# Gated state-space and convolution block with squared-ReLU feed-forward and RMS normalization

A Trainium2 kernel in Tile, and a series of changes to it. Each change is traced through the code, then its result is given.

The kernel splits float32 weights and activations into F32R high and low parts and forms each weight-matrix product with three TensorE matmuls that accumulate in PSUM. After the state-space and convolution branches are gated, merged and projected, four row blocks of `w1` are computed plainly. The rest of `w1` goes in 14 groups and `w2`, except two slabs, in 12, each a scheme of seven products in `seven` and `last_product`. The callback `after(i)` of `seven` advances the preparation of the group's own weights and the next group's. Raw weights and weight sums share the six slots of `wpool` (tag "w"), while most operands live in `apool`, `late` and `tpool`. Data dependencies and the release of slots order the engines, so the order in which tiles of one tag are first written decides whether a slot is available.

## The inputs

The reference program's inputs, by name, type and shape:

~~~text
x: float32 [1, 1024, 1024]
norm_mix_g: float32 [1, 1024]
w_in: float32 [1, 1024, 5632]
b_in: float32 [1, 5632]
lam_re: float32 [1, 32, 64]
lam_im: float32 [1, 32, 64]
log_dt: float32 [1, 32]
ssm_b_re: float32 [1, 32, 64, 16]
ssm_b_im: float32 [1, 32, 64, 16]
ssm_c_re: float32 [1, 32, 16, 64]
ssm_c_im: float32 [1, 32, 16, 64]
ssm_d: float32 [1, 512]
w_glu_a: float32 [1, 512, 1024]
w_glu_b: float32 [1, 512, 1024]
conv_w: float32 [1, 3, 1024]
conv_b: float32 [1, 1024]
w_conv_out: float32 [1, 1024, 1024]
w_out: float32 [1, 1024, 1024]
norm_mlp_g: float32 [1, 1024]
w_ff1: float32 [1, 1024, 4096]
w_ff2: float32 [1, 4096, 1024]
norm_final_g: float32 [1024]
~~~

## The kernel

This version passes the check below. Parts that the changes do not touch are left out, as marked.

~~~python
import math
from contextlib import ExitStack
import concourse.bass as bass
import concourse.tile as tile
from concourse import mybir
from concourse._compat import with_exitstack
from concourse.masks import make_identity
F32 = mybir.dt.float32
F32R = mybir.dt.float32r
I32 = mybir.dt.int32
AF = mybir.ActivationFunctionType
ALU = mybir.AluOpType
P = 128
D = 1024
S = 1024
HALF = 512
EPS = 1e-6
MAGIC = 12582912.0
NQ = 16
CH = 4
NC = S // CH
DFF = 4096
N_PLAIN = 4
N_GROUP = (32 - N_PLAIN) // 2
FIRST_PLAIN = 32 - N_PLAIN
N_CHUNK = 3
LAST = 256
PREPARE = 20.0
N_WARM = 9
BESIDE = {"u": 0.4, "val": 0.62, "cg": 0.25, "bg": 0.38, "co": 0.28, "gs": 0.5, "gc": 0.5, "glu": 0.3}
C_LRE, C_LIM, C_LDT, C_DSK, C_BIN, C_G1, C_G2, C_GF, C_CW, C_CB = 0, 16, 32, 48, 64, 108, 116, 124, 132, 156
N_PAR = 164
X_OF = {"P1": "B11", "P5": "t1", "P2": "B21", "P6": "n2", "P3": "B22", "P7": "t3", "P4": "t4"}
@with_exitstack
def block_kernel(ctx, tc, x_t, par, ssm, w_u, win, wco, wglu, wo, w1, w2, out):
    nc = tc.nc
    V, A, G, T = nc.vector, nc.scalar, nc.gpsimd, nc.tensor
    cpool = ctx.enter_context(tc.tile_pool(name="cpool", bufs=1))
    wpool = ctx.enter_context(tc.tile_pool(name="wpool", bufs=6))
    tpool = ctx.enter_context(tc.tile_pool(name="tpool", bufs=6))
    apool = ctx.enter_context(tc.tile_pool(name="apool", bufs=34))
    psum_ctx = ctx.enter_context(ExitStack())
    psum = psum_ctx.enter_context(tc.tile_pool(name="psum", bufs=8, space=bass.MemoryType.PSUM))
    def unit(name, dt=F32):
        return apool.tile([P, S], dt, tag="u", name=name)
    def half(name, dt=F32):
        return tpool.tile([P, HALF], dt, tag="t", name=name)
    def bank(name):
        return psum.tile([P, HALF], F32, tag="b", name=name)
    HS = [slice(0, HALF), slice(HALF, S)]
    pt = cpool.tile([P, N_PAR], F32, name="pt")
    ident = cpool.tile([P, P], F32, name="ident")
    ones32 = cpool.tile([P, P], F32, name="ones32")
    mhalf = cpool.tile([P, P], F32R, name="mhalf")
    def col(c):
        return pt[:, c:c + 1]
    stream = []
    raws, parts = {}, {}
    def w_load(n):
        if n < len(stream) and n not in raws:
            r = wpool.tile([P, 8, P], F32, tag="w", name=f"wr{n}")
            nc.sync.dma_start(r, stream[n])
            raws[n] = r
    def w_split(n):
        if n < len(stream):
            r = raws.pop(n)
            hi = wpool.tile([P, 8, P], F32R, tag="w", name=f"wh{n}")
            lo = wpool.tile([P, 8, P], F32R, tag="w", name=f"wl{n}")
            A.activation(hi, r, AF.Copy)
            V.tensor_sub(lo, r, hi.bitcast(F32))
            parts[n] = (hi, lo)
    beside = []
    clock = {"pe": 0.0, "credit": 0.0, "job": None}
    def start(gen):
        beside.append([gen, 0.0])
    def draw():
        moved = True
        while moved and clock["credit"] > 0:
            moved = False
            for item in list(beside):
# ... lines 81 to 84 left out
                if took is None:
                    beside.remove(item)
                elif took < 0:
                    item[1] = clock["pe"] - took
                else:
                    clock["credit"] -= took
        clock["credit"] = min(clock["credit"], 1.0)
    def drain():
        while beside:
            clock["pe"] += 1.0
            clock["credit"] = 1.0
            draw()
    def products(ps, w, idx, xs, cols, start=True, stop=True):
        wh, wl = w
        n = len(idx)
        for i, (j, (xh, xl)) in enumerate(zip(idx, xs)):
            T.matmul(ps, wh[:, j, :], xh[:, cols], start=start and i == 0, stop=False)
            T.matmul(ps, wh[:, j, :], xl[:, cols], start=False, stop=False)
            T.matmul(ps, wl[:, j, :], xh[:, cols], start=False, stop=stop and i == n - 1)
            t = 3 * 0.216 * (cols.stop - cols.start) / HALF
            clock["pe"] += t
            clock["credit"] += BESIDE.get(clock["job"], 0.0) * t
            if i % 4 == 3 or i == n - 1:
                draw()
    conv_out_after = {2: 0, 4: 1, 6: 2}
    order = [("u", 3)]
    for i in range(8):
# ... lines 112 to 115 left out
        order += [("cg", i), ("bg", i)]
    order += [("gs", 0), ("co", 3, 0), ("co", 3, 1)]
    order += [("gc", i) for i in range(8)]
    order += [("gs", i) for i in range(1, 8)]
    order += [("glu", i) for i in range(8)]
    base = {"u": 0, "bg": 4, "cg": 12, "val": 20, "gs": 28, "gc": 36}
    for job in order:
        k = job[0]
        if k in base:
            stream.append(win[base[k] + job[1]])
        elif k == "co":
            stream.append(wco[2 * job[1] + job[2]])
        else:
# ... lines 129 to 137 left out
    for k in range(8):
        if k in (0, 1) or k % 2 == 0:
# ... lines 140 to 143 left out
            for i in range(n):
                w0[k + i] = (w, i * 3 * P)
            nc.sync.dma_start(w[0].rearrange("p (k m) -> p k m", k=n), w_u[:, k:k + n, :])
        t = unit(f"xr{k}")
        if k == 0:
            nc.sync.dma_start(pt, par)
            for h in range(2):
                nc.sync.dma_start(t[:, HS[h]], x_t[0:P, HS[h]])
        else:
            nc.sync.dma_start(t, x_t[k * P:(k + 1) * P, :])
        xr.append(t)
    for n in range(2):
        w_load(n)
    cvs = ctx.enter_context(ExitStack())
    spool = cvs.enter_context(tc.tile_pool(name="spool", bufs=1))
    swork = cvs.enter_context(tc.tile_pool(name="swork", bufs=12))
    xg = []
    sq = unit("sq")
    def add_square(k):
        if k == 0:
            A.activation(sq, xr[k], AF.Square)
        else:
            A.activation(xr[k], xr[k], AF.Square)
            V.tensor_add(sq, sq, xr[k])
    for k in range(8):
        xh, xl = unit(f"xh{k}", F32R), unit(f"xl{k}", F32R)
        (wr, wh, wl), o = w0[k]
        if o == 0:
            A.activation(wh, wr, AF.Copy)
            V.tensor_sub(wl, wr, wh.bitcast(F32))
        for c in HS if k == 0 else [slice(0, S)]:
            A.activation(xh[:, c], xr[k][:, c], AF.Copy, scale=col(C_G1 + k))
            V.scalar_tensor_tensor(
                xl[:, c], xr[k][:, c], col(C_G1 + k), xh[:, c].bitcast(F32), op0=ALU.mult, op1=ALU.subtract
# ... lines 178 to 182 left out
    U = [None] * 4
    ut = [None] * 4
    def evac_u(b, ps):
        ut[b] = unit(f"ut{b}")
        for h in range(2):
            V.tensor_mul(ut[b][:, HS[h]], ps[h], rstd[:, HS[h]])
# ... lines 189 to 204 left out
    def sp(name, w=NQ):
        if name not in names:
            if name in ("th", "tl", "mags"):
                names[name] = spool.tile([P, w], F32, name=f"sp_{name}")
            else:
                o = scratch["used"]
                scratch["used"] = o + w
                names[name] = scratch["t"][:, o:o + w]
        return names[name]
    bc_raw = spool.tile([P, 4, NQ, 16], F32, name="bc_raw")
    bbr = spool.tile([P, NQ, 16], F32, name="bbr")
    bbi = spool.tile([P, NQ, 16], F32, name="bbi")
    asc_r = spool.tile([P, NQ, 5], F32, name="asc_r")
    asc_i = spool.tile([P, NQ, 5], F32, name="asc_i")
    dsc_r = spool.tile([P, NQ, 4], F32, name="dsc_r")
    dsc_i = spool.tile([P, NQ, 4], F32, name="dsc_i")
    iota = spool.tile([P, NC], F32, name="iota")
    Bk = spool.tile([P, 2, 2, P], F32, name="Bk")
    Vk2 = [spool.tile([P, 2, 2, 160], F32, name=f"Vk{i}") for i in range(2)]
    Mk2 = [spool.tile([P, 2, P], F32, name=f"Mk{i}") for i in range(2)]
    WT = spool.tile([P, 2, 2, P], F32, name="WT")
    def rint(dst, src):
        V.tensor_scalar(dst, src, MAGIC, MAGIC, op0=ALU.add, op1=ALU.subtract)
    class E:
        tensor_scalar = G.tensor_scalar
        tensor_copy = G.tensor_copy
        def scalar_tensor_tensor(out, a, scalar, b, op0, op1):
            t = sp("product", 2 * NQ)[:, :out.shape[1]]
            G.tensor_scalar(t, a, scalar, None, op0=op0)
            G.tensor_tensor(out, t, b, op=op1)
        def tensor_mul(out, a, b):
            G.tensor_tensor(out, a, b, op=ALU.mult)
        def tensor_add(out, a, b):
            G.tensor_tensor(out, a, b, op=ALU.add)
        def tensor_sub(out, a, b):
            G.tensor_tensor(out, a, b, op=ALU.subtract)
        def rint(out, a):
            G.tensor_scalar(out, a, MAGIC, MAGIC, op0=ALU.add, op1=ALU.subtract)
    def exp_into(dst, src, w, nm):
        x, k, r, p, k1 = (sp(f"e{nm}{i}", w) for i in range(5))
        i1, i2 = (sp(f"e{nm}{i}", w).bitcast(I32) for i in (5, 6))
        E.tensor_scalar(x, src, -104.0, 89.0, op0=ALU.max, op1=ALU.min)
        E.tensor_scalar(k, x, 1.4426950408889634, None, op0=ALU.mult)
        E.rint(k, k)
# ... lines 249 to 260 left out
    def ssm_params():
        scratch["t"] = unit("scratch")
        nc.sync.dma_start(bc_raw, ssm.rearrange("p (f q c) -> p f q c", f=4, q=NQ))
        ii = unit("iota_i").bitcast(I32)[:, :NC]
        G.iota(ii, pattern=[[1, NC]], base=0, channel_multiplier=0)
# ... lines 266 to 386 left out
    def sh(name):
        return swork.tile([P, HALF], F32, tag="sh", name=name)
    def u_of(qq):
        return U[qq // 4][:, qq % 4, :]
    def ssm_step(s):
# ... lines 392 to 440 left out
        for i in range(2):
            for r in range(2):
                T.matmul(
                    psk[:32, i * P:(i + 1) * P], Bk[:, i, r, 96:128], Vk[:, i, r, 0:P], start=r == 0, stop=r == 1
                )
        A.activation(WT.rearrange("p a r m -> p (a r m)"), pst, AF.Copy)
        pk = psk[:32, :2 * P].rearrange("p (a m) -> p a m", a=2)
        for m in range(4):
            A.activation(Mk[32 * m:32 * m + 32, :, 32 * m:], pk[:, :, :P - 32 * m], AF.Copy)
        yield -4.0
        pr, pi = bank(f"psxr{s}"), bank(f"psxi{s}")
# ... lines 452 to 510 left out
    def inv_rms(ps, sums, nm):
# ... lines 512 to 526 left out
        if n <= 2:
# ... lines 528 to 535 left out
            return
        hi = t[:, 32:32 + n].bitcast(F32R)
        V.tensor_copy(hi, y)
        V.tensor_sub(z, y, hi.bitcast(F32))
        ds = []
        for i, src in enumerate((hi.bitcast(F32), z)):
            d = half(f"{nm}d{i}", F32R)[:, :w]
            V.tensor_mul(
                d.rearrange("p (j t) -> p j t", j=n),
                ident.unsqueeze(1).to_broadcast([P, n, P]),
                src.unsqueeze(2).to_broadcast([P, n, P]),
            )
            ds.append(d)
# ... lines 549 to 557 left out
    for k in range(8):
# ... lines 559 to 564 left out
        if k == 7:
            for h in range(2):
                next(steps[h])
                A.activation(rstd[:, HS[h]], psr[h], AF.Copy)
        for h in range(2):
            for e in range(3):
# ... lines 571 to 580 left out
    def ssm_z():
        for b in range(4):
            zt = late.tile([P, S], F32, tag="l", name=f"zt{b}")
            zv = zt.rearrange("p (c j) -> p j c", j=CH)
            for q in range(4):
                for j in range(CH):
                    o, i = zv[32 * q:32 * q + 32, j, :], U[b][32 * j:32 * j + 32, q, :]
                    if (q + j) % 2:
                        A.activation(o, i, AF.Copy, scale=0.5)
                    else:
                        V.tensor_scalar(o, i, 0.5, None, op0=ALU.mult)
                yield 0.4
            zh = late.tile([P, S], F32R, tag="l", name=f"zh{b}")
            zl = late.tile([P, S], F32R, tag="l", name=f"zl{b}")
            yield -2.0
            A.activation(zh, zt, AF.Copy)
            yield -2.0
            V.tensor_sub(zl, zt, zh.bitcast(F32))
            zz[b] = (zh, zl)
            yield 1.1
    vg = [None] * 8
    Y = [None] * 8
    gs = [None] * 8
    merged = [None] * 8
    cur = {}
    late = None
    h = [None] * 8
    wo_w = []
    dram = ctx.enter_context(tc.tile_pool(name="dram", bufs=1, space=bass.MemoryType.DRAM))
    hd = [dram.tile([P, S], F32, tag=f"hd{i}", name=f"hd{i}") for i in range(8)]
    h2d = {i: dram.tile([P, S], F32, tag=f"h2d{i}", name=f"h2d{i}") for i in range(8 * N_CHUNK, DFF // P)}
    xd = {
        (q, nm): dram.tile([P, 4, HALF], F32, tag=f"xd{q}{nm}", name=f"xd{q}{nm}")
        for q in range(N_CHUNK) for nm in X_OF.values()
    }
    def load_x(i):
        h[i] = late.tile([P, S], F32, tag="l", name=f"h{i}")
        nc.sync.dma_start(h[i], x_t[i * P:(i + 1) * P, :])
    def wtile(nm):
        return wpool.tile([P, 8, P], F32R, tag="w", name=nm)
    def blocks8(nm):
        return unit(nm, F32R).rearrange("p (k m) -> p k m", k=8)
    def raw_load(src, nm):
        r = wpool.tile([P, 8, P], F32, tag="w", name=f"r{nm}")
        nc.sync.dma_start(r, src)
        return r
    def cut(r, nm, mk):
        hi, lo = mk(f"h{nm}"), mk(f"l{nm}")
        A.activation(hi, r, AF.Copy)
        V.tensor_sub(lo, r, hi.bitcast(F32))
        return hi, lo
    wo_raw = {}
    def wo_load(i):
        if i < 8:
            r = unit(f"rwo{i}").rearrange("p (k m) -> p k m", k=8)
            nc.sync.dma_start(r, wo[i])
            wo_raw[i] = r
    def wo_cut(i):
        if i < 8:
            wo_w.append(cut(wo_raw.pop(i), f"wo{i}", blocks8))
    def in_proj(n):
        ps = [bank(f"ps{n}_{i}") for i in range(2)]
        for i in range(2):
            products(ps[i], parts[n], range(8), xg, HS[i])
        return ps
    for n in range(n_main):
        job = order[n]
        k, i = job[0], job[1]
        clock["job"] = k
        w_load(n + 2)
        w_split(n + 1)
        w_load(n + 3)
        w = parts.get(n)
        if k == "glu" and i >= 2:
            wo_load(i - 2)
            if i > 2:
                wo_cut(i - 3)
        if n == n_main - 1:
            for e in range(4):
                load_x(e)
        if k == "gs" and i == 1:
            drain()
            cvs.close()
            late = ctx.enter_context(tc.tile_pool(name="late", bufs=12))
            start(ssm_z())
        if k == "glu" and i == 0:
            drain()
        if k in base:
            ps = in_proj(n)
        elif k == "co":
            ps = []
            for ii in range(4):
                for hh in range(2):
# ... lines 674 to 676 left out
                    if i == 0:
                        if hh == 0:
                            Y[o] = unit(f"Y{o}")
                        A.activation(Y[o][:, HS[hh]], p, AF.Copy)
                    else:
                        V.tensor_add(Y[o][:, HS[hh]], p, Y[o][:, HS[hh]])
        elif k == "glu":
            ps = []
            for hh in range(2):
# ... lines 686 to 689 left out
        if k == "u":
            evac_u(i, ps)
            start(cut_u())
            start(ssm_step(0))
        elif k == "val":
            cur["v"] = []
            for hh in range(2):
# ... lines 697 to 700 left out
        elif k == "cg":
            vp = spool.tile([P, S + 2], F32, tag="vp", name=f"vp{i}")
# ... lines 703 to 711 left out
            for hh in range(2):
# ... lines 713 to 722 left out
                cur["o"].append(o)
        elif k == "bg":
            vh, vl = unit(f"vh{i}", F32R), unit(f"vl{i}", F32R)
            for hh in range(2):
# ... lines 727 to 731 left out
                )
                A.activation(vh[:, HS[hh]], t2, AF.Copy)
                V.tensor_sub(vl[:, HS[hh]], t2, vh[:, HS[hh]].bitcast(F32))
            vg[i] = (vh, vl)
        elif k in ("gs", "gc"):
            if k == "gs":
                gs[i] = unit(f"gs{i}")
            for hh in range(2):
                t = half(f"g1_{n}_{hh}")
                V.tensor_mul(t, ps[hh], rstd[:, HS[hh]])
                b = col(C_BIN + base[k] + i)
                if k == "gs":
                    A.activation(gs[i][:, HS[hh]], t, AF.Sigmoid, bias=b)
                else:
                    t2 = half(f"g2_{n}_{hh}")
                    A.activation(t2, t, AF.Sigmoid, bias=b)
                    V.tensor_mul(Y[i][:, HS[hh]], Y[i][:, HS[hh]], t2)
        elif k == "glu":
            mh, ml = unit(f"mh{i}", F32R), unit(f"ml{i}", F32R)
            for hh in range(2):
# ... lines 752 to 754 left out
                V.tensor_mul(t2, pa, t)
                V.tensor_mul(t2, t2, gs[i][:, HS[hh]])
                V.tensor_add(t2, t2, Y[i][:, HS[hh]])
                A.activation(mh[:, HS[hh]], t2, AF.Copy)
                V.tensor_sub(ml[:, HS[hh]], t2, mh[:, HS[hh]].bitcast(F32))
            merged[i] = (mh, ml)
# ... lines 761 to 782 left out
    def rms_steps(hh):
        c = HS[hh]
        p = bank(f"pr2{hh}")
        g = inv_rms(p, [ssum[:, c]], f"n{hh}")
        next(g)
        yield
        next(g)
        A.activation(r2[:, c], p, AF.Copy)
        yield
    xop = {}
    def put(name, kb, src):
        if (name, kb // 2) not in xop:
            xop[name, kb // 2] = [unit(f"x{q}{name}{kb // 2}", F32R) for q in "hl"]
        o = slice((kb % 2) * HALF, (kb % 2 + 1) * HALF)
        hi, lo = (t[:, o] for t in xop[name, kb // 2])
        A.activation(hi, src, AF.Copy)
        low.append((lo, src, hi))
        lows(2)
    low = []
    def lows(keep=0):
        while len(low) > keep:
            lo, src, hi = low.pop(0)
            V.tensor_sub(lo, src, hi.bitcast(F32))
    def operand(name, kb):
        o = slice((kb % 2) * HALF, (kb % 2 + 1) * HALF)
        return [t[:, o] for t in xop[name, kb // 2]]
    def normed(k, hh):
        c = HS[hh]
        V.scalar_tensor_tensor(h[k][:, c], h[k][:, c], col(C_G2 + k), r2[:, c], op0=ALU.mult, op1=ALU.mult)
        put(f"B{1 + k // 4}{1 + hh}", k % 4, h[k][:, c])
    rms = {}
    def during_second(i):
        if i == 0:
            rms[0] = rms_steps(0)
            next(rms[0])
        elif i == 1:
            next(rms[0])
        elif i < 6:
            for k in ((0, 1), (4, 5), (2, 3), (6, 7))[i - 2]:
                normed(k, 0)
# ... lines 823 to 827 left out
    def plain_cut(i):
        if i < N_PLAIN and len(plain_w) == i:
            mk = wtile if i < 2 else blocks8
            plain_w.append(cut(raw_load(w1[FIRST_PLAIN + i], f"p{i}"), f"p{i}", mk))
    def square_out(b, hh, r):
        f = half(f"f{b}_{hh}")
        V.tensor_mul(f, r, r)
        nc.gpsimd.dma_start(h2d[b][:, HS[hh]], f)
    def plain(b, hh, beside=None, mid=None):
        p = bank(f"pp{b}_{hh}")
        wh, wl = plain_w[b]
        for i, k in enumerate((0, 1, 4, 5, 2, 3, 6, 7)):
# ... lines 840 to 842 left out
            T.matmul(p, wl[:, k, :], xh, start=False, stop=i == 7)
            if i == 3 and mid:
                mid()
        if beside:
# ... lines 847 to 851 left out
    wo_half(1, during_second)
    def four(t):
        return t.rearrange("p (a k m) -> p a k m", a=2, k=4)
    def l4(nm):
        return four(late.tile([P, S], F32R, tag="l", name=nm))
    def u4(nm):
        return four(unit(nm, F32R))
    gw = {}
    def rows_of(g):
        if g < 2:
            return 8 * N_CHUNK + 2 * g, 8 * N_CHUNK + 2 * g + 1
        q, c = divmod(g - 2, 4)
        return 8 * q + c, 8 * q + 4 + c
    def group_load(g):
        if g >= N_GROUP + 4 * N_CHUNK:
            return
        if g < N_GROUP:
            srcs = [w1[b] for b in rows_of(g)]
        else:
            q, e = divmod(g - N_GROUP, 4)
            srcs = [w2[4 * (2 * q + a) + e] for a in range(2)]
        gw[g] = {"raw": [
            raw_load(src, f"g{g}_{j}").rearrange("p (a k) m -> p a k m", a=2) for j, src in enumerate(srcs)
        ]}
    def w_parts(g):
        (r0, r1), w = gw[g]["raw"], gw[g]
        second = g >= N_GROUP
        a11, a22 = r0[:, 0], r1[:, 1]
        a12, a21 = (r1[:, 0], r0[:, 1]) if second else (r0[:, 1], r1[:, 0])
        full, single = (r1, a11) if second else (r0, a22)
        src = {"0": full, "3": single}
        of = {"1": ("P5", "P6"), "2": ("P3", "P7"), "0": ("P2", "P4") if second else ("P1", "P2"),
              "3": ("P1",) if second else ("P4",)}
        hi, lo = {}, {}
        def tile_for(kind, nm):
            if nm == "3":
                return half(f"g{kind}3_{g}", F32R).rearrange("p (k m) -> p k m", k=4)
            return (u4 if second and nm != "1" else l4)(f"g{kind}{nm}_{g}")
        def sums(nm):
            t = four(unit(f"gs{nm}_{g}")) if g == 0 else wpool.tile(
                [P, 8, P], F32, tag="w", name=f"gs{nm}_{g}").rearrange("p (a k) m -> p a k m", a=2)
            src[nm] = t
            if nm == "1":
                V.tensor_add(t[:, 0], a21, a22)
                V.tensor_add(t[:, 1], t[:, 0], a11)
            else:
                V.tensor_add(t[:, 0], src["1"][:, 1], a12)
                V.tensor_add(t[:, 1], a11, a21)
        def high(nm):
            hi[nm] = tile_for("h", nm)
            A.activation(hi[nm], src[nm], AF.Copy)
        def lower(nm):
            lo[nm] = tile_for("l", nm)
            V.tensor_sub(lo[nm], src[nm], hi[nm].bitcast(F32))
            for i, name in enumerate(of[nm]):
                w[name] = (hi[nm], lo[nm]) if nm == "3" else (hi[nm][:, i], lo[nm][:, i])
        return sums, high, lower
    def steps_of(g, plan):
        for step in plan:
            for what in step.split():
                gw[g]["do"]["shl".index(what[0])](what[1])
            yield
    FIRST = ["s1 h0", "s2 h1 l0", "h2 l1", "l2"], ["", "", "h3", "l3"]
    SECOND = ["", "", "", "s1 h3", "h1 l3", "l1"], ["s2 h0", "l0 h2", "l2"]
    def group_steps(g, own):
        if g >= N_GROUP + 4 * N_CHUNK:
            return iter(())
        if "do" not in gw[g]:
            gw[g]["do"] = w_parts(g)
        return steps_of(g, (SECOND if g >= N_GROUP else FIRST)[own])
    def chain(p, g, name, first):
        wh, wl = gw[g][name]
        for kb in range(4):
            xh, xl = operand(X_OF[name], kb) if g < N_GROUP else operand2(g, X_OF[name], kb)
            T.matmul(p, wh[:, kb, :], xh, start=first and kb == 0, stop=False, skip_group_check=True)
            T.matmul(p, wh[:, kb, :], xl, start=False, stop=False, skip_group_check=True)
            T.matmul(p, wl[:, kb, :], xh, start=False, stop=kb == 3, skip_group_check=True)
    def sum_steps():
        for kb in range(4):
            t = half(f"t1_{kb}")
            V.tensor_sub(t, h[kb][:, HS[0]], h[kb][:, HS[1]])
            put("t1", kb, t)
            yield
        for kb in range(4):
            b11, b12 = (h[kb][:, HS[i]] for i in range(2))
            V.tensor_sub(b12, b12, h[kb + 4][:, HS[1]])
            V.tensor_sub(b11, b11, b12)
            put("n2", kb, b11)
            yield
        for kb in range(4):
# ... lines 942 to 949 left out
    def some(n, *ks):
        def f():
            for k in ks:
                normed(k, 1)
            if ks and n:
                lows()
            for _ in range(n):
                next(sums, None)
        return f
    def rms_first():
        rms[1] = rms_steps(1)
        next(rms[1])
    def group_first():
        next(prep0)
        next(prep0)
    group_load(0)
    prep0 = group_steps(0, 0)
    plain(0, 0, group_first, rms_first)
# ... lines 968 to 972 left out
    plain(3, 1, some(2))
    group_load(1)
    plain(0, 1, some(2))
    seeds = [bank(f"seed{i}") for i in range(2)]
# ... lines 977 to 981 left out
    def relu_square(t):
        V.scalar_tensor_tensor(t, t, 0.0, t, op0=ALU.max, op1=ALU.mult)
# ... lines 984 to 987 left out
    def slab_load(s):
        for c in range(4):
            t = unit(f"fl{s}_{c}", F32R)
            nc.sync.dma_start(t.bitcast(F32), h2d[4 * s + c])
            raw2[s, c] = t
    def slab_cut(s, c):
        hi, lo = unit(f"fh{s}_{c}", F32R), raw2.pop((s, c))
        A.activation(hi, lo.bitcast(F32), AF.Copy)
        V.tensor_sub(lo, lo.bitcast(F32), hi.bitcast(F32))
        slab.setdefault(s, []).append((hi, lo))
    def w2_cut(n, mk=wtile):
        w2p[n] = cut(raw_load(w2[n], f"w2_{n}"), f"w2_{n}", mk)
    xq = {}
    def x_load(q, name):
        ts = []
        for u in range(2):
            t = unit(f"xl{q}{name}{u}", F32R)
            nc.sync.dma_start(t.bitcast(F32), xd[q, name][:, 2 * u:2 * u + 2, :].rearrange("p k t -> p (k t)"))
            ts.append(t)
        xq[q, name] = ts
    def x_cut(q, name):
        ops = []
        for u, t in enumerate(xq[q, name]):
            hi = unit(f"xh{q}{name}{u}", F32R)
            A.activation(hi, t.bitcast(F32), AF.Copy)
            low.append((t, t.bitcast(F32), hi))
            lows(1)
            ops.append((hi, t))
        lows()
        xq[q, name] = ops
    def operand2(g, name, kb):
        return [t[:, (kb % 2) * HALF:(kb % 2 + 1) * HALF] for t in xq[(g - N_GROUP) // 4, name][kb // 2]]
    def seven(g, after):
        seed = seeds[g % 2]
        pa, pe = bank(f"pa{g}"), bank(f"pe{g}")
        chain(pa, g, "P1", True)
        A.activation(seed, pa, AF.Copy, scale=-1.0)
        after(0)
        if g not in (0, N_GROUP):
            last_product(g - 1)
        after(1)
        chain(pe, g, "P5", True)
        s5, v2 = half(f"s5_{g}"), half(f"v2_{g}")
        A.activation(s5, pe, AF.Copy)
        after(2)
        chain(pa, g, "P2", False)
        done(g, "c11", pa, None)
        after(3)
        chain(seed, g, "P6", False)
        A.activation(v2, seed, AF.Copy)
        after(4)
        chain(pe, g, "P3", False)
        done(g, "c12", pe, v2)
        after(5)
        chain(seed, g, "P7", False)
        done(g, "c22", seed, s5)
        after(6)
    def last_product(g):
        chain(seeds[g % 2], g, "P4", False)
        done(g, "c21", seeds[g % 2], None)
    held = {}
    def done(g, quad, ps, less):
        i, hh = int(quad[1]) - 1, int(quad[2]) - 1
        if g >= N_GROUP:
            y = h[2 * ((g - N_GROUP) % 4) + i][:, HS[hh]]
            V.tensor_add(y, ps, y)
            if less is not None:
# ... lines 1055 to 1058 left out
        def out_of(name, t):
            nc.gpsimd.dma_start(xd[q, name][:, c, :], t)
        hold = held.setdefault(g, {})
        if paired and quad == "c11":
            hold.update({k: unit(f"hold{k}_{g}") for k in "a"})
        elif paired and quad == "c12":
            hold.update({k: unit(f"hold{k}_{g}") for k in "b"})
        elif paired and quad == "c22":
            hold.update({k: unit(f"hold{k}_{g}") for k in "c"})
        if paired and quad != "c21":
            t = hold[{"c11": "a", "c12": "a", "c22": "c"}[quad]][:, HS[1 if quad == "c12" else 0]]
        else:
# ... lines 1071 to 1073 left out
            A.activation(r, ps, AF.Relu)
            V.tensor_mul(t, r, r)
        else:
            V.tensor_sub(t, ps, less)
            relu_square(t)
        if not paired:
            nc.gpsimd.dma_start(h2d[rows_of(g)[i]][:, HS[hh]], t)
            return
        if quad != "c12":
            out_of(f"B{quad[1:]}", t)
        if quad == "c12":
            t1 = hold["b"][:, HS[0]]
            V.tensor_sub(t1, hold["a"][:, HS[0]], t)
            out_of("t1", t1)
        elif quad == "c22":
            t3, n2 = hold["b"][:, HS[1]], hold["c"][:, HS[1]]
            V.tensor_sub(t3, hold["a"][:, HS[1]], t)
            out_of("t3", t3)
            V.tensor_sub(n2, hold["a"][:, HS[0]], t3)
            out_of("n2", n2)
        elif quad == "c21":
            t4 = half(f"t4_{g}")
            V.tensor_sub(t4, t, hold["c"][:, HS[1]])
            out_of("t4", t4)
    plain_slab = 2 * N_CHUNK
    for g in range(N_GROUP):
        last_g = g == N_GROUP - 1
        if g == 0:
            for _ in prep0:
                pass
        preps = [group_steps(g, 1), group_steps(g + 1, 0) if not last_g else iter(())]
        def after(i):
            for prep in preps:
                next(prep, None)
            if i == 4 and g + 2 < N_GROUP:
                group_load(g + 2)
            if last_g:
                if i == 2:
                    slab_load(plain_slab)
                elif 3 <= i:
                    slab_cut(plain_slab, i - 3)
                if i == 4:
                    w2_cut(4 * plain_slab)
        seven(g, after)
    last_product(N_GROUP - 1)
    h = []
    for e in range(8):
        t = late.tile([P, S], F32, tag="l", name=f"ha{e}")
        nc.sync.dma_start(t, hd[e])
        h.append(t)
    names_x = list(X_OF.values())
    g0 = N_GROUP
    for j in range(16):
        n, ii, hh = 4 * plain_slab + j // 4, (j // 2) % 2, j % 2
        if j % 4 == 0 and j < 12:
            w2_cut(n + 1)
        if j == 9:
            group_load(g0)
            prep = group_steps(g0, 0)
        e = 2 * (j // 4) + ii
        p = bank(f"pf{n}_{ii}_{hh}")
        products(p, w2p[n], range(4 * ii, 4 * ii + 4), slab[plain_slab], HS[hh])
        V.tensor_add(h[e][:, HS[hh]], p, h[e][:, HS[hh]])
        if j % 2 and j < 12:
            x_load(0, names_x[j // 2])
            if j > 1:
                x_cut(0, names_x[j // 2 - 1])
        if j >= 10:
            next(prep, None)
    group_load(g0 + 1)
    for g in range(g0, g0 + 4 * N_CHUNK):
        q, e = divmod(g - g0, 4)
        final = g == g0 + 4 * N_CHUNK - 1
        preps = [group_steps(g, 1), group_steps(g + 1, 0)]
        def after(i):
            if e == 0:
                if q == 0:
                    if i == 0:
                        x_cut(0, "t3")
                        x_load(0, "t4")
                    elif i == 2:
                        x_cut(0, "t4")
                elif i == 0:
                    x_cut(q, "B22")
                elif i == 1:
                    x_load(q, "t4")
                elif i == 2:
                    x_cut(q, "t3")
                elif i == 4:
                    x_cut(q, "t4")
            if e == 3 and not final:
                if i != 1:
                    x_load(q + 1, names_x[max(i - 1, 0)])
                if i >= 3:
                    x_cut(q + 1, names_x[i - 3])
            if final:
                if i == 0:
                    slab_load(n_slab - 1)
                if i in (2, 4):
                    for k in range(3) if i == 2 else (3,):
                        n = 4 * (n_slab - 1) + k
                        w2p[n] = raw_load(w2[n], f"w2_{n}")
                if i >= 2:
                    if i < 6:
                        slab_cut(n_slab - 1, i - 2)
                    if i > 2:
                        n = 4 * (n_slab - 1) + i - 3
                        w2p[n] = cut(w2p[n], f"w2_{n}", blocks8)
            for prep in preps:
                next(prep, None)
            if i == 6:
                group_load(g + 2)
        seven(g, after)
    last_product(g0 + 4 * N_CHUNK - 1)
    fw = [w2p[4 * (n_slab - 1) + g] for g in range(4)]
    xs = slab[n_slab - 1]
    def finish(c0, sums, hf):
        p = bank(f"pz{c0}")[:, :LAST]
        g = inv_rms(p, sums, f"z{c0}")
        yield
        next(g)
        yield
        yield
        next(g)
        for i in range(4):
            t = hf[i // 2][:, 2 * (i % 2):2 * (i % 2) + 2, :]
            V.tensor_mul(t, t, p.unsqueeze(1).to_broadcast([P, 2, LAST]))
            o = out[i * 2 * P:(i + 1) * 2 * P, c0:c0 + LAST]
            nc.sync.dma_start(o.rearrange("(e p) t -> p e t", p=P), t)
            if i % 2:
                yield
    pend = None
    for c0 in range(0, S, LAST):
        c = slice(c0, c0 + LAST)
        sums = unit(f"sums{c0}")[:, :LAST]
        hf = [unit(f"hf{c0}_{i}").rearrange("p (e t) -> p e t", e=4) for i in range(2)]
        squares = []
        for e in range(8):
            p = bank(f"pl{c0}_{e}")[:, :LAST]
# ... lines 1213 to 1218 left out
            if e < 6:
                A.activation(t, t, AF.Copy, scale=col(C_GF + e))
            if e > 1:
                V.tensor_add(sums, sums, squares[e - 1])
            if pend:
                next(pend, None)
        for e in (6, 7):
            t = hf[1][:, e - 4, :]
            A.activation(t, t, AF.Copy, scale=col(C_GF + e))
        pend = finish(c0, [sums, squares[7]], hf)
    for _ in pend:
        pass
def _layout(x, norm_mix_g, w_in, b_in, lam_re, lam_im, log_dt, ssm_b_re, ssm_b_im, ssm_c_re, ssm_c_im,
# ... lines 1232 to 1236 left out
    def state(a):
        return a.reshape(NQ, 2, 64).transpose(1, 2, 0).reshape(P, NQ)
    def chan(a):
        return a.reshape(-1, P).T
# ... lines 1241 to 1247 left out
    def blocks(w):
        return c(w.reshape(w.shape[0] // P, P, w.shape[1] // P, P).transpose(2, 1, 0, 3))
# ... lines 1250 to 1253 left out
    return {
        "x_t": c(x0.T), "par": c(par), "ssm": c(np.concatenate(b4 + c4, axis=1)),
        "w_u": c(win[:3].transpose(1, 2, 0, 3).reshape(P, 8, 3 * P)), "win": win, "wco": c(co), "wglu": c(gl),
        "wo": blocks(w_out[0]), "w1": blocks(w_ff1[0]), "w2": c(f2),
    }
def kernel(**inputs):
# ... lines 1260 to 1264 left out
    aps = {
        k: nc.dram_tensor(f"in_{k}", a.shape, mybir.dt.from_np(a.dtype), kind="ExternalInput").ap()
        for k, a in arrays.items()
    }
    out = nc.dram_tensor("out_t", (D, S), F32, kind="ExternalOutput").ap()
# ... lines 1270 to 1274 left out
~~~

## The check

Each version is built for the chip and then run in the instruction-level simulator with its race detector on. The run must end, and the outputs must be finite and agree with the reference within bounds. A version can fail by a data race (a PSUM bank conflict among them), a semaphore race, a deadlock, NaN or inf, wrong values, a read of memory that it has not written, or a refusal by the build. The simulator fills memory that was never written with NaN and refuses most reads of bytes that still belong to an earlier tile. Tile gives a tile its slot at its first write; tiles of one tag take their slots in the order in which the code first writes them, while other ready work may be reordered; a deadlock over slots is found when the kernel is built.

## Change 1, to the kernel above

~~~diff
--- before.py
+++ after.py
@@ -1098,6 +1098,8 @@
     plain_slab = 2 * N_CHUNK
     for g in range(N_GROUP):
         last_g = g == N_GROUP - 1
+        if g + 2 < N_GROUP:
+            group_load(g + 2)
         if g == 0:
             for _ in prep0:
                 pass
@@ -1105,8 +1107,6 @@
         def after(i):
             for prep in preps:
                 next(prep, None)
-            if i == 4 and g + 2 < N_GROUP:
-                group_load(g + 2)
             if last_g:
                 if i == 2:
                     slab_load(plain_slab)
@@ -1144,6 +1144,7 @@
     for g in range(g0, g0 + 4 * N_CHUNK):
         q, e = divmod(g - g0, 4)
         final = g == g0 + 4 * N_CHUNK - 1
+        group_load(g + 2)
         preps = [group_steps(g, 1), group_steps(g + 1, 0)]
         def after(i):
             if e == 0:
@@ -1169,11 +1170,10 @@
             if final:
                 if i == 0:
                     slab_load(n_slab - 1)
-                if i in (2, 4):
-                    for k in range(3) if i == 2 else (3,):
+                    for k in range(4):
                         n = 4 * (n_slab - 1) + k
                         w2p[n] = raw_load(w2[n], f"w2_{n}")
-                if i >= 2:
+                elif i >= 2:
                     if i < 6:
                         slab_cut(n_slab - 1, i - 2)
                     if i > 2:
@@ -1181,8 +1181,6 @@
                         w2p[n] = cut(w2p[n], f"w2_{n}", blocks8)
             for prep in preps:
                 next(prep, None)
-            if i == 6:
-                group_load(g + 2)
         seven(g, after)
     last_product(g0 + 4 * N_CHUNK - 1)
     fw = [w2p[4 * (n_slab - 1) + g] for g in range(4)]
~~~

The change moves `group_load(g + 2)` from inside `after` to the top of both group loops, and issues the last four `w2` raw loads together at step 0. Two things are to be checked: whether in the second loop the six `wpool` slots admit the raws of `g + 2` ahead of `gs2_g`, and whether in the final group they admit all four `w2` raws ahead of `gs2_g`.

In the second loop the top of group g has five `w` tiles live: `gs1_g`, the two raws of g and the two of g + 1. Two more make seven against `bufs=6`, ahead of the `s2` that would free `gs1_g`. In the final group three live tiles plus four `w2` raws are also seven. Both places are short, but the first loop is written ahead of them and is met first.

There, at g = 0, `rg0_0` is done with after `l0`, and group 0's sums are `unit` tiles. The moved load leaves `rg0_1`, `rg1_0`, `rg1_1`, `rg2_0`, `rg2_1` held, and `"s1 h0"` at `after(0)` adds `gs1_1`, the sixth.

At `after(1)`, `s2` must write `gs2_1`. `gs1_1`, `rg1_0` and `rg1_1` are its own inputs. `rg0_1` waits for group 0's `l3` at `after(3)`, a `V.tensor_sub` behind this add; under `tc.manual_schedule()` VectorE issues its instructions in the order in which the code writes them. Group 2's raws are read only later. No slot can come free: deadlock.

Verdict: it deadlocks.

Result: the version deadlocked.

~~~text
DeadlockException: Deadlock detected!
Tile gs2_1_6513 (needed by I-6514, InstTensorTensor from kernel.py::898) is waiting for a slot of tag 'w' of pool 'wpool' (bufs=6); all of that tag's slots are held by gs1_1_6508, rg0_1_6100, rg1_0_6385, rg1_1_6387, rg2_0_6483, rg2_1_6485.
If the tiles on a line above must be live at the same time, raise bufs= for their tag or give some of them another tag.
  line 1268, in kernel: with tile.TileContext(nc) as tc, tc.manual_schedule():
~~~

## Change 2, to the kernel above

~~~diff
--- before.py
+++ after.py
@@ -888,7 +888,7 @@
                 return half(f"g{kind}3_{g}", F32R).rearrange("p (k m) -> p k m", k=4)
             return (u4 if second and nm != "1" else l4)(f"g{kind}{nm}_{g}")
         def sums(nm):
-            t = four(unit(f"gs{nm}_{g}")) if g == 0 else wpool.tile(
+            t = four(unit(f"gs{nm}_{g}")) if g == 0 and nm == "1" else wpool.tile(
                 [P, 8, P], F32, tag="w", name=f"gs{nm}_{g}").rearrange("p (a k) m -> p a k m", a=2)
             src[nm] = t
             if nm == "1":
@@ -911,7 +911,7 @@
             for what in step.split():
                 gw[g]["do"]["shl".index(what[0])](what[1])
             yield
-    FIRST = ["s1 h0", "s2 h1 l0", "h2 l1", "l2"], ["", "", "h3", "l3"]
+    FIRST = ["", "", "s1 h0", "l0 h1", "l1"], ["s2 h2", "l2", "h3", "l3"]
     SECOND = ["", "", "", "s1 h3", "h1 l3", "l1"], ["s2 h0", "l0 h2", "l2"]
     def group_steps(g, own):
         if g >= N_GROUP + 4 * N_CHUNK:
~~~

The change puts group 0's second sum tile in `wpool` and respaces `FIRST`, so that `s2`, `h2` and `l2` run in the group's own steps. Two things are to be checked: whether the six `wpool` slots can hold `gs1_g` until `s2` beside the raw tiles loaded meanwhile, and whether `gw[g]` has every entry, `P3` and `P7` included, before the `chain` that reads it.

In group g's first steps `s1` reads both raws and writes `gs1_g`; `s2` reads both again with `gs1_g`. At the top of g, `gs1_g`, the raws of g and the raws of g + 1 are live: five. `"s2 h2"` at `after(0)` adds `gs2_g`, the sixth, then ends `gs1_g` and `rg{g}_0`. `l2` at `after(1)` ends `gs2_g`. `gs1` of g + 1 comes at `after(2)`, `l3` ends `rg{g}_1` at `after(3)`, and three remain when `after(4)` loads two: five. In group 0 `gs1_0` is a `unit` tile, so `gs2_0` is the fifth beside four raws once `plain` has read the `plain_w` tiles. Six slots suffice.

`lower` fills `gw[g]`. `l0` (`P1`, `P2`) and `l1` (`P5`, `P6`) fall in `after(3)` and `after(4)` of the preceding group; group 0 gets them from `for _ in prep0`. `l2` gives `P3` and `P7` at `after(1)`, while `seven` chains them after `after(4)` and `after(5)`. `l3` gives `P4` at `after(3)`, ahead of `last_product(g)`. Every entry exists before its `chain`.

Verdict: it passes the check.

Result: the version passed the check.

## Change 3, to the kernel above

~~~diff
--- before.py
+++ after.py
@@ -620,21 +620,19 @@
         return wpool.tile([P, 8, P], F32R, tag="w", name=nm)
     def blocks8(nm):
         return unit(nm, F32R).rearrange("p (k m) -> p k m", k=8)
-    def raw_load(src, nm):
-        r = wpool.tile([P, 8, P], F32, tag="w", name=f"r{nm}")
-        nc.sync.dma_start(r, src)
+    def raw_load(src, nm, mk=wtile):
+        r = mk(f"l{nm}")
+        nc.sync.dma_start(r.bitcast(F32), src)
         return r
     def cut(r, nm, mk):
-        hi, lo = mk(f"h{nm}"), mk(f"l{nm}")
-        A.activation(hi, r, AF.Copy)
-        V.tensor_sub(lo, r, hi.bitcast(F32))
-        return hi, lo
+        hi = mk(f"h{nm}")
+        A.activation(hi, r.bitcast(F32), AF.Copy)
+        V.tensor_sub(r, r.bitcast(F32), hi.bitcast(F32))
+        return hi, r
     wo_raw = {}
     def wo_load(i):
         if i < 8:
-            r = unit(f"rwo{i}").rearrange("p (k m) -> p k m", k=8)
-            nc.sync.dma_start(r, wo[i])
-            wo_raw[i] = r
+            wo_raw[i] = raw_load(wo[i], f"wo{i}", blocks8)
     def wo_cut(i):
         if i < 8:
             wo_w.append(cut(wo_raw.pop(i), f"wo{i}", blocks8))
~~~

The change loads raw weights into `F32R` tiles, and `cut` writes the low part over the raw tile instead of a new one. Two things are to be checked: whether `wpool` still has slots for group 0's raws while the low parts in `plain_w` occupy it, and whether `w_parts` reads full float32 values from raw tiles now typed `F32R`.

`plain_cut` calls `raw_load` without `mk`, so the raws of all four plain blocks are `wtile`s, and `cut` returns each as the low part: four slots that live until `plain` has read them. The high parts of blocks 0 and 1 are `wtile`s too. All six slots are full when `group_load(0)` writes its first raw.

Each block serves both halves; `plain(3, 1, some(2))` and `plain(0, 1, some(2))` come later. `group_first`, passed to `plain(0, 0, ...)`, issues `s1`, whose `V.tensor_add` awaits group 0's raws. `rms_first` stops `rms_steps(1)` before `r2` is written, so `normed(k, 1)`, which makes the second half's operands on V, stands behind that add. Under `tc.manual_schedule()` VectorE issues its instructions in the order in which the code writes them. No second half runs, no slot is released, and the raw never loads.

For the types, the DMA stores full words through `r.bitcast(F32)`, while `sums`, `high` and `lower` read those raws without a bitcast. Those reads decide nothing here: they need a raw that gets no slot.

Verdict: it deadlocks.

Result: the version deadlocked.

~~~text
DeadlockException: Deadlock detected!
Tile lg0_0_6086 (needed by I-6087, InstDMACopy from kernel.py::625) is waiting for a slot of tag 'w' of pool 'wpool' (bufs=6); all of that tag's slots are held by hp0_5968, hp1_6013, lp0_5966, lp1_6011, lp2_6046, lp3_6081.
If the tiles on a line above must be live at the same time, raise bufs= for their tag or give some of them another tag.
  line 1268, in kernel: with tile.TileContext(nc) as tc, tc.manual_schedule():
~~~

## Change 4, to the kernel above

~~~diff
--- before.py
+++ after.py
@@ -1098,6 +1098,8 @@
     plain_slab = 2 * N_CHUNK
     for g in range(N_GROUP):
         last_g = g == N_GROUP - 1
+        if g + 2 < N_GROUP:
+            group_load(g + 2)
         if g == 0:
             for _ in prep0:
                 pass
@@ -1144,6 +1146,7 @@
     for g in range(g0, g0 + 4 * N_CHUNK):
         q, e = divmod(g - g0, 4)
         final = g == g0 + 4 * N_CHUNK - 1
+        group_load(g + 2)
         preps = [group_steps(g, 1), group_steps(g + 1, 0)]
         def after(i):
             if e == 0:
@@ -1169,11 +1172,10 @@
             if final:
                 if i == 0:
                     slab_load(n_slab - 1)
-                if i in (2, 4):
-                    for k in range(3) if i == 2 else (3,):
+                    for k in range(4):
                         n = 4 * (n_slab - 1) + k
                         w2p[n] = raw_load(w2[n], f"w2_{n}")
-                if i >= 2:
+                elif i >= 2:
                     if i < 6:
                         slab_cut(n_slab - 1, i - 2)
                     if i > 2:
@@ -1181,8 +1183,6 @@
                         w2p[n] = cut(w2p[n], f"w2_{n}", blocks8)
             for prep in preps:
                 next(prep, None)
-            if i == 6:
-                group_load(g + 2)
         seven(g, after)
     last_product(g0 + 4 * N_CHUNK - 1)
     fw = [w2p[4 * (n_slab - 1) + g] for g in range(4)]
~~~

The change adds a `group_load(g + 2)` at the top of the first loop beside the existing one, moves the second loop's to its top, and issues the last four `w2` loads at step 0. Two things are to be checked: whether the first loop's repeated load leaves `gw[g + 2]` and `wpool` usable, and whether the second loop's raws of `g + 2` get slots ahead of `gs2_g`.

In the first loop step 4 loads g + 2 again and replaces `gw[g + 2]`. `group_steps(g + 2, 0)` is called only at the top of g + 1, so `w_parts` takes the second pair. The first pair has no accessor but its own DMA, and its slots are released once that lands. At g = 0 this leaves `rg0_1`, two raws of group 1, `gs1_1` and `gs2_1`: five of six. The repeat blocks nothing.

The second loop begins at g = 14. `prep` has already written `gs1_14`, and the raws of 14 and 15 are loaded: five slots. `group_load(16)` gives `rg16_0` the sixth, and `rg16_1` finds none.

`gs1_14`, `rg14_0` and `rg14_1` are all inputs of `s2` at `after(0)`. That step first writes `gs2_14`, a `w` tile behind `rg16_1` in code order, so it cannot go first. The raws of 15 wait for `gs1_15`, and `rg16_0` for `gs1_16`, both later still. The circle is closed. The final group's four `w2` loads, three live plus four, also exceed six but come eleven groups later.

Verdict: it deadlocks.

Result: the version deadlocked.

~~~text
DeadlockException: Deadlock detected!
Tile rg16_1_8856 (needed by I-8857, InstDMACopy from kernel.py::625) is waiting for a slot of tag 'w' of pool 'wpool' (bufs=6); all of that tag's slots are held by gs1_14_8811, rg14_0_8717, rg14_1_8719, rg15_0_8850, rg15_1_8852, rg16_0_8854.
If the tiles on a line above must be live at the same time, raise bufs= for their tag or give some of them another tag.
  line 1270, in kernel: with tile.TileContext(nc) as tc, tc.manual_schedule():
~~~

## Change 5, to the kernel above

~~~diff
--- before.py
+++ after.py
@@ -1169,11 +1169,10 @@
             if final:
                 if i == 0:
                     slab_load(n_slab - 1)
-                if i in (2, 4):
-                    for k in range(3) if i == 2 else (3,):
+                    for k in range(4):
                         n = 4 * (n_slab - 1) + k
                         w2p[n] = raw_load(w2[n], f"w2_{n}")
-                if i >= 2:
+                elif i >= 2:
                     if i < 6:
                         slab_cut(n_slab - 1, i - 2)
                     if i > 2:
~~~

The change issues the last four `w2` raw loads together at step 0 of the final group, instead of three at step 2 and one at step 4. Two things are to be checked: whether the six `wpool` slots admit all four raws ahead of `gs2_g` while `gs1_g` and the group's raws are live, and whether each `cut` into `apool` can run without awaiting a later `wpool` release.

The final group is g = 25, and `group_load` returns at once for 26 and 27, so no later raws are live. Step 0 runs the `if final:` part ahead of `next(prep, None)`, hence ahead of `"s2 h0"`. `gs1_25`, `rg25_0` and `rg25_1` hold three slots. The `w2` raws for k = 0, 1, 2 take the other three, and k = 3 finds none. `gs1_25` and both group raws are inputs of `s2`, which first writes `gs2_25`. That is a `w` tile the code writes after the fourth raw, so it cannot take a slot first.

The other three holders are freed by `cut`, from step 3 on. `cut` writes `blocks8` tiles of `apool`, tag "u", and needs no `wpool` slot of its own. But `h2` at step 1 writes a `u4` tile of the same tag earlier in the code, and it reads `gs2_25`. So every `cut` waits for `h2`, `h2` for `s2`, `s2` for a slot behind the fourth raw, and the fourth raw for `s2` or a `cut`. Nothing can move.

Verdict: it deadlocks.

Result: the version deadlocked.

~~~text
DeadlockException: Deadlock detected!
Tile rw2_31_10327 (needed by I-10328, InstDMACopy from kernel.py::625) is waiting for a slot of tag 'w' of pool 'wpool' (bufs=6); all of that tag's slots are held by gs1_25_10246, rg25_0_10175, rg25_1_10177, rw2_28_10321, rw2_29_10323, rw2_30_10325.
If the tiles on a line above must be live at the same time, raise bufs= for their tag or give some of them another tag.
  line 1269, in kernel: with tile.TileContext(nc) as tc, tc.manual_schedule():
~~~
